# A change to a kernel

A Trainium2 kernel in Tile for eight cores. Each change is traced through the code before it is run; then its result is given, and at the end why.

## The inputs

From the reference program:

~~~python
D_MODEL = 1024
BATCH = 1
SEQ = 256
DEPTH = 2
CONV_WIDTH = 512
CONV_HEADS = 8
CONV_HEAD_DIM = CONV_WIDTH // CONV_HEADS
CONV_K = 3
GMLP_WIDTH = 512
GMLP_HEADS = 4
GMLP_HEAD_DIM = GMLP_WIDTH // GMLP_HEADS
CHUNK = 128
MIX_WIDTH = CONV_WIDTH + GMLP_WIDTH
IN_PROJ_WIDTH = 3 * CONV_WIDTH + 2 * GMLP_WIDTH
D_FF_DENSE = 2816
N_EXPERTS = 8
TOP_K = 2
D_FF_EXPERT = 3584
N_DENSE = (DEPTH + 1) // 2
N_MOE = DEPTH // 2
ALPHA = (2 * DEPTH) ** 0.25
BETA = (8 * DEPTH) ** -0.25
LN_EPS = 1e-5
RMS_EPS = 1e-6
kernel_name = "hybrid_conv_sgu_moe_deepnorm"
_drawn_inputs = setup_float32
def setup_float32(seed: int = 0) -> dict:
    key = jax.random.key(0)
    ks = jax.random.split(key, 24)
    n = jax.random.normal
    f32 = jnp.float32
    return {
        "x": n(ks[0], (BATCH, SEQ, D_MODEL), f32),
        "w_in": n(ks[1], (DEPTH, D_MODEL, IN_PROJ_WIDTH), f32) * D_MODEL ** -0.5,
        "conv_w": n(ks[2], (DEPTH, CONV_K, CONV_WIDTH), f32) * CONV_K ** -0.5,
        "v_g": 1.0 + 0.01 * n(ks[3], (DEPTH, GMLP_WIDTH), f32),
        "v_b": 0.01 * n(ks[4], (DEPTH, GMLP_WIDTH), f32),
        "w_s": n(ks[5], (DEPTH, GMLP_HEADS, CHUNK, CHUNK), f32) * CHUNK ** -0.5,
        "b_s": 1.0 + 0.01 * n(ks[6], (DEPTH, GMLP_HEADS, CHUNK), f32),
        "out_g": 1.0 + 0.01 * n(ks[7], (DEPTH, MIX_WIDTH), f32),
        "w_out": n(ks[8], (DEPTH, MIX_WIDTH, D_MODEL), f32) * (BETA * MIX_WIDTH ** -0.5),
        "ln1_g": 1.0 + 0.01 * n(ks[9], (DEPTH, D_MODEL), f32),
        "ln1_b": 0.01 * n(ks[10], (DEPTH, D_MODEL), f32),
        "ln2_g": 1.0 + 0.01 * n(ks[11], (DEPTH, D_MODEL), f32),
        "ln2_b": 0.01 * n(ks[12], (DEPTH, D_MODEL), f32),
        "w_gate": n(ks[13], (N_DENSE, D_MODEL, D_FF_DENSE), f32) * D_MODEL ** -0.5,
        "w_up": n(ks[14], (N_DENSE, D_MODEL, D_FF_DENSE), f32) * D_MODEL ** -0.5,
        "w_down": n(ks[15], (N_DENSE, D_FF_DENSE, D_MODEL), f32) * (BETA * D_FF_DENSE ** -0.5),
        "w_router": n(ks[16], (N_MOE, D_MODEL, N_EXPERTS), f32) * D_MODEL ** -0.5,
        "we_gate": n(ks[17], (N_MOE, N_EXPERTS, D_MODEL, D_FF_EXPERT), f32) * D_MODEL ** -0.5,
        "we_up": n(ks[18], (N_MOE, N_EXPERTS, D_MODEL, D_FF_EXPERT), f32) * D_MODEL ** -0.5,
        "we_down": n(ks[19], (N_MOE, N_EXPERTS, D_FF_EXPERT, D_MODEL), f32) * (BETA * D_FF_EXPERT ** -0.5),
    }
def setup_float32(seed=0):
    import zlib
    import numpy as np
    out = dict(_drawn_inputs(seed))
    spreads = {}
    factors = {'v_g': 8.0,
     'v_b': 8.0,
     'b_s': 8.0,
     'out_g': 8.0,
     'ln1_g': 3.076,
     'ln1_b': 2.963,
     'ln2_g': 3.458,
     'ln2_b': 3.134}
    for name, (base, spread) in spreads.items():
        noise = np.random.default_rng([zlib.crc32(name.encode()), seed]).standard_normal(out[name].shape)
        drawn = base * np.exp(spread * noise) if base else spread * noise
        out[name] = __import__('jax').numpy.asarray(drawn.astype(out[name].dtype))
    for name, factor in factors.items():
        out[name] = (out[name] * factor).astype(out[name].dtype)
    return out
def setup_inputs():
    return {k: jnp.asarray(v).astype(jnp.bfloat16) for k, v in setup_float32(0).items()}
~~~

## The kernel

This version passes the check below. Parts that the changes do not touch are left out, as marked.

~~~python
import concourse.bass as bass
import concourse.tile as tile
from concourse import mybir
BF = mybir.dt.bfloat16
F32 = mybir.dt.float32
I32 = mybir.dt.int32
ALU = mybir.AluOpType
ACT = mybir.ActivationFunctionType
AX = mybir.AxisListType
G8 = [list(range(8))]
CORES = ("core_a", "core_b", "hbm")
PAIRS = ("core_a", "core_b")
# ... lines 13 to 20 left out
        "v_g": (None, PAIRS),
        "v_b": (None, PAIRS),
        "w_s": (None, PAIRS, None, None),
        "b_s": (None, PAIRS, None),
        "w_out": (None, None, CORES),
        "w_gate": (None, None, CORES),
        "w_up": (None, None, CORES),
        "w_down": (None, CORES, None),
        "we_gate": (None, PAIRS, None, "hbm"),
        "we_up": (None, PAIRS, None, "hbm"),
        "we_down": (None, PAIRS, "hbm", None),
    }
def order(tc, i, after, what):
    tc.add_manual_dep(i.ins, after.ins.name,
                      mybir.DependencyInfo(mybir.DependencyClass.NoSync, mybir.DependencyReason.DATA), reason=what)
class InOrder:
    def __init__(self, tc, engine):
        self.tc, self.engine, self.last = tc, engine, None
    def chain(self, i):
        if self.last is not None:
            order(self.tc, i, self.last, "program order")
        self.last = i
        return i
# ... lines 44 to 49 stand in the diff
        self.V = InOrder(tc, tc.nc.vector)
        self.S = InOrder(tc, tc.nc.scalar)
        self.T = InOrder(tc, tc.nc.tensor)
        self.prev = []
    def bulk(self, dst, src, window):
        i = self.tc.nc.sync.dma_start(out=dst, in_=src)
        if len(self.prev) >= window:
            self.tc.add_manual_dep(
                i.ins, self.prev[-window].ins.name,
                mybir.DependencyInfo(mybir.DependencyClass.Sync, mybir.DependencyReason.DATA),
                reason="window of weight loads")
        self.prev.append(i)
def load_small(tc, k, ins, pid):
    nc = tc.nc
    W = k.wp
    a = nc.scalar
    grp = pid // 2
    st = k.stage = W.tile([128, 128], BF, name="stage")
    k.V.memset(st[:], 0.0)
    for i, nm in enumerate(["ln1_g", "ln1_b", "ln2_g", "ln2_b"]):
        a.dma_start(out=st[i * 16:(i + 1) * 16, :], in_=ins[nm].rearrange("l (dt p) -> (l dt) p", p=128))
    a.dma_start(out=st[64:70, :], in_=ins["conv_w"].rearrange("l k n -> (l k) n"))
    a.dma_start(out=st[70:72, :], in_=ins["v_g"][:, :])
# ... lines 73 to 81 left out
def load_all(tc, k, ins, pid):
    nc = tc.nc
    W = k.wp
# ... lines 85 to 90 left out
    def mixer_w(l, groups, window):
# ... lines 92 to 94 left out
        src = ins["w_in"][l].rearrange("(kt p) (g n) -> p kt g n", p=128, n=512)
        for g in groups:
            k.bulk(w[:, :, g, :], src[:, :, g, bass.ds(grp * 128, 128)], window)
    def mixer_wo(l):
        w = W.tile([128, 8, 128], BF, name=f"wo{l}")
        k.bulk(w[:], ins["w_out"][l].rearrange("(kt p) d -> p kt d", p=128), 2)
# ... lines 101 to 103 left out
    k.wg = W.tile([128, 8, 352], BF, name="wg")
    k.wu = W.tile([128, 8, 352], BF, name="wu")
    for t, nm in ((k.wg, "w_gate"), (k.wu, "w_up")):
        src = ins[nm][0].rearrange("(kt p) f -> p kt f", p=128)
        for hf in range(2):
            k.bulk(t[:, hf * 4:hf * 4 + 4, :], src[:, hf * 4:hf * 4 + 4, :], 2)
    k.wd = W.tile([128, 3, 1024], BF, name="wd")
    for f, n in enumerate(FD):
        k.bulk(k.wd[0:n, f, :], ins["w_down"][0, f * 128:f * 128 + n], 2)
    mixer_w(1, (4, 3, 1, 2, 0), 2)
    mixer_wo(1)
    k.wr = W.tile([128, 8, 8], BF, name="wr")
    k.bulk(k.wr[:], ins["w_router"][0].rearrange("(dt p) e -> p dt e", p=128), 2)
    k.gbrow = W.tile([128, 1024], BF, name="gbrow")
    nc.gpsimd.memset(k.gbrow[:], 0.0)
    k.bulk(k.gbrow[0:1, :], ins["ln1_g"][1:2, :], 2)
    k.bulk(k.gbrow[32:33, :], ins["ln1_b"][1:2, :], 2)
def load_experts(tc, k, ins):
    gsrc = ins["we_gate"][0].rearrange("e (kt p) f -> e p kt f", p=128)
    usrc = ins["we_up"][0].rearrange("e (kt p) f -> e p kt f", p=128)
    esrc = ins["we_down"][0].rearrange("e (ft p) d -> e p ft d", p=128)
    k.eg, k.eu, k.ed = [], [], []
    def slots():
# ... lines 127 to 133 stand in the diff
            for i in range(n):
                yield t[:, i, :]
        while True:
            yield k.ep.tile([128, 2048], BF, name="ew")[:]
    free = slots()
    n = 0
    yield
    for j in range(14):
# ... lines 142 to 148 stand in the diff
    for j in range(14):
        t = next(free).rearrange("p (a d) -> p a d", a=2)
        for hf in range(2):
            k.bulk(t[:, hf, :], esrc[j // 7, :, (j % 7) * 2 + hf, :], 5)
        k.ed.append(t)
        yield
def eye(nc, k, t, n):
    k.V.memset(t[:], 1.0)
    nc.gpsimd.affine_select(out=t[:], in_=t[:], pattern=[[1, n]], compare_op=ALU.is_equal,
                            fill=0.0, base=0, channel_multiplier=-1)
def consts(tc, k):
    nc = tc.nc
    C = k.cp
    V = k.V
    k.ident = C.tile([128, 128], BF, name="ident")
    eye(nc, k, k.ident, 128)
    k.identf = C.tile([128, 128], F32, name="identf")
    V.tensor_copy(k.identf[:], k.ident[:])
    io = C.tile([128, 256], F32, name="iota")
    nc.gpsimd.iota(out=io[:], pattern=[[1, 256]], base=0, channel_multiplier=0, allow_small_or_imprecise_dtypes=True)
    k.iota = io
    k.nf = C.tile([128, 1], F32, name="nf")
    V.tensor_copy(k.nf[:], io[:, bass.ds(k.pid % 2, 1)])
# ... lines 172 to 179 left out
    for i, off in enumerate((2, -126)):
        nc.gpsimd.affine_select(out=k.idw[:, i, :], in_=k.idw[:, i, :], pattern=[[1, 130]], compare_op=ALU.is_equal,
                                fill=0.0, base=-off, channel_multiplier=-1)
# ... lines 183 to 214 left out
    ps = k.ps.tile([128, 128], BF, name="bank")
# ... lines 216 to 253 left out
def start_x(tc, k):
    nc = tc.nc
    xg = k.act.tile([128, 8, 1, 258], BF, name="xg0")
    nc.gpsimd.memset(xg[:, :, :, 0:2], 0.0)
    for n in range(2):
        ps = k.ps.tile([128, 8, 128], BF, name="bank")
        for dt in range(8):
            k.T.transpose(ps[:, dt, :], k.x_tm[:, n, dt * 128:(dt + 1) * 128], k.ident[:])
        dst = xg[:, :, 0, 2 + n * 128:2 + (n + 1) * 128]
        k.V.tensor_copy(dst, ps[:])
    k.xg = xg
    k.xs = k.act.tile([128, 256], F32, name="xs")
    k.V.tensor_copy(k.xs[:], xg[:, bass.ds(k.pid, 1), 0, 2:258].rearrange("p o t -> p (o t)"))
def rank2_rows(tc, k, lhs_gb, w_of, n, name):
    ps = k.ps.tile([33, n], F32, name="bank")
# ... lines 269 to 271 left out
    k.S.copy(t[:], ps[:])
# ... lines 273 to 275 left out
    ps = k.ps.tile([128, 6, 33], F32, name="bank")
# ... lines 277 to 284 left out
    k.V.tensor_scalar(out=k.nc_f[:], in0=ps[:, :, 0], scalar1=-1.0, scalar2=None, op0=ALU.mult)
    k.V.tensor_copy(k.e_f[:], ps[:, :, 32])
def rep_rows(tc, k, row, n, name):
    nc = tc.nc
    ps = k.ps.tile([128, 2, n], F32, name="bank")
    for i in range(2):
        k.T.matmul(ps[:, i, :], lhsT=k.sel2[:, i, :], rhs=row[:], start=True, stop=True)
    t = k.cp.tile([128, 2, n], F32, name=name)
    k.V.tensor_copy(t[:], ps[:])
    return t
def pre_rows(tc, k):
    w = k.win[1]
    k.ce_p = rank2_rows(tc, k, k.gb[1, 0], lambda kt: w[:, kt, 0:4, :].rearrange("p g n -> p (g n)"), 512, "ce_p")
    k.ce_v = rank2_rows(tc, k, k.gb[1, 0], lambda kt: w[:, kt, 4, :], 128, "ce_v")
    k.ce_r = rank2_rows(tc, k, k.gb[0, 1], lambda kt: k.wr[:, kt, :], 8, "ce_r")
def pre_rep(tc, k):
    V = k.V
    k.ceV = rep_rows(tc, k, k.ce_v, 128, "ceV")
    k.ceB = rep_rows(tc, k, k.ce_r, 8, "ceB")
    k.lnwr = k.cp.tile([128, 9], F32, name="lnwr")
    V.tensor_copy(k.lnwr[:, 0:1], k.lnw[:])
    V.tensor_scalar(out=k.lnwr[:, 1:9], in0=k.wr[:, bass.ds(k.pid, 1), :].rearrange("p o e -> p (o e)"),
                    scalar1=own_g(k, 0, 1), scalar2=None, op0=ALU.mult)
def mixer(tc, k, l, cc, sems, gap=lambda: None):
# ... lines 309 to 314 stand in the diff
    first = l == 0
    s_v, s_c, s_s = sems
    n0 = k.n0
    def proj(ps, g, width):
        off = n0 if width == 130 else n0 + 2
        i = 0
        for a in range(hl):
            for kt in range(8):
                mm(ps, lhsT=w[:, kt, g, :], rhs=xg[:, kt, a, bass.ds(off, width)], start=i == 0 and g in (3, 1),
                   stop=first and i == 8 * hl - 1, skip_group_check=True)
                i += 1
    pv = k.ps.tile([128, 128], F32, name="bank")
    i = 0
    for a in range(hl):
# ... lines 329 to 335 stand in the diff
    else:
        token_stats(tc, k, False)
# ... lines 338 to 362 stand in the diff
        V.reduce_sum(out=tot[:], in_=sta[:].rearrange("p (h n) f -> p n f h", n=2)[:, bass.ds(k.n, 1), :, :]
                     .rearrange("p o f h -> p (o f) h"), axis=AX.X)
        mu = A.tile([128, 1], F32, name="vmu")
        V.tensor_scalar(out=mu[:], in0=tot[:, 0:1], scalar1=1.0 / 512, scalar2=None, op0=ALU.mult)
        nv = A.tile([128, 1], F32, name="vnv")
        V.scalar_tensor_tensor(out=nv[:], in0=tot[:, 0:1], scalar=mu[:], in1=tot[:, 1:2], op0=ALU.mult, op1=ALU.subtract)
# ... lines 369 to 375 stand in the diff
        V.tensor_scalar(out=t0[:], in0=hp[:, 0:128], scalar1=k.par[:, cw:cw + 1], scalar2=None, op0=ALU.mult)
        for j in (1, 2):
            V.scalar_tensor_tensor(out=t0[:], in0=hp[:, j:j + 128], scalar=k.par[:, cw + j:cw + j + 1],
                                   in1=t0[:], op0=ALU.mult, op1=ALU.add)
    if first:
        params(tc, k)
        proj(pu[:, 0, :], 3, 128)
        k.S.activation(u[:], pu[:, 0, :], ACT.Gelu)
# ... lines 384 to 390 stand in the diff
        V.tensor_mul(hp[:], c_sb[:], pch[:, 1, :])
        conv_taps()
        proj(pu[:, 1, :], 0, 128)
        V.tensor_mul(y[:, 0, :], pu[:, 1, :], t0[:])
    else:
        proj(pu[:, 0, :], 3, 128)
        proj(pch[:, 0, :], 1, 130)
        proj(pch[:, 1, :], 2, 130)
        dg = A.tile([128, 3, 130], F32, name="dgw")
        V.tensor_mul(dg[:], k.idw[:, 0, :].unsqueeze(1).broadcast_to([128, 3, 130]),
                     own[:, 0:3].unsqueeze(2).broadcast_to([128, 3, 130]))
        V.tensor_mul(dg[:, :, 0:2], k.idw[:, 1, 0:2].unsqueeze(1).broadcast_to([128, 3, 2]),
                     own[:, 3:6].unsqueeze(2).broadcast_to([128, 3, 2]))
# ... lines 404 to 419 stand in the diff
        rank2(pch[:, 1, :], 2, 130)
        proj(pu[:, 1, :], 0, 128)
# ... lines 422 to 442 stand in the diff
           skip_group_check=True)
        k.S.activation(rr[:, i, :], pss[:, i, :], ACT.Ln, bias=k.eps_rms[:])
        k.S.activation(rr[:, i, :], rr[:, i, :], ACT.Exp, scale=-0.5)
    def share(i, sem):
        yn = A.tile([128, 2, 128], BF, name=f"yn{i}")
        V.scalar_tensor_tensor(out=yf[:, i, :], in0=y[:, i, :], scalar=k.par[:, 72 + 2 * l + i:73 + 2 * l + i],
                               in1=rr[:, i, :], op0=ALU.mult, op1=ALU.mult)
        V.tensor_copy(yn[:, 0, :], yf[:, i, :])
        V.tensor_sub(yn[:, 1, :], yf[:, i, :], yn[:, 0, :])
        ya = k.d[f"ya{i}"]
        inc = cc.remote_dma_broadcast_einops(ya[:], yn[:], remote_sem=sem, repeat="R p h t -> S p R h t")
# ... lines 454 to 460 stand in the diff
    rms(1)
    ys = share(1, s_s)
    pm = k.ps.tile([128, 256], F32, name="bank")
    def contract(i, ya):
        v = ya[:].rearrange("p (j n) h t -> p j h n t", n=2)
        for j in range(4):
            for a in range(2):
                mm(pm[:].rearrange("p (n t) -> p n t", n=2), lhsT=k.wo[l][:, i * 4 + j, :], rhs=v[:, j, a],
                   start=i == 0 and j == 0 and a == 0, stop=i == 1 and j == 3 and a == 1)
    gap()
    contract(0, yc)
    contract(1, ys)
    return pm
def send_z(tc, k, pm, a, l, route=False):
    nc = tc.nc
    A = k.act
    V = k.V
    if route:
        xg = A.tile([128, 8, 256], BF, name="xg")
        dst, pat, w = xg[:], "R p t -> S p R t", 10
    else:
        xg = A.tile([128, 8, 2, 258], BF, name="xg")
        nc.gpsimd.memset(xg[:, :, :, 0:2], 0.0)
        dst, pat, w = xg[:, :, :, 2:258], "R p h t -> S p R h t", 2
    sta = A.tile([128, 8, 2 * w], F32, name=f"zsta{w}")
    with tc.collective(replica_groups=G8, shared_outs=[dst, sta[:]], sems=2) as cc:
        s_z, s_t = cc.sems
        z = A.tile([128, 256], F32, name="zown")
        V.scalar_tensor_tensor(out=z[:], in0=k.xs[:], scalar=ALPHA, in1=pm, op0=ALU.mult, op1=ALU.add)
# ... lines 490 to 497 left out
        inc = cc.remote_dma_broadcast_einops(dst, mine[:, 0, :] if route else mine[:], remote_sem=s_z, repeat=pat)
        cc.wait_inc(s_z, inc, acquire=[dst])
        k.xg = xg
# ... lines 501 to 509 left out
        inc = cc.remote_dma_broadcast_einops(sta[:], st[:], remote_sem=s_t, repeat="R p f -> S p R f")
        cc.wait_inc(s_t, inc, acquire=[sta[:]])
# ... lines 512 to 514 left out
    A = k.act
    V = k.V
    half = A.tile([128, n], I32, name=f"nr_h{n}")
    V.tensor_scalar(out=half[:], in0=var[:].bitcast(I32), scalar1=1, scalar2=None, op0=ALU.arith_shift_right)
    g = A.tile([128, n], I32, name=f"nr_g{n}")
    V.tensor_scalar(out=g[:], in0=half[:], scalar1=-1.0, scalar2=float(0x5F3759DF), op0=ALU.mult, op1=ALU.add)
# ... lines 521 to 524 left out
        V.scalar_tensor_tensor(out=t[:], in0=t[:], scalar=-0.5, in1=var[:], op0=ALU.mult, op1=ALU.mult)
        V.scalar_tensor_tensor(out=out[:], in0=t[:], scalar=1.5, in1=y, op0=ALU.add, op1=ALU.mult)
        y = out[:]
def token_stats(tc, k, on_act):
    nc = tc.nc
    A = k.act
    V = k.V
    w = k.zsta.shape[2] // 2
    tot = A.tile([128, 2, w], F32, name=f"ztot{w}")
    V.reduce_sum(out=tot[:].rearrange("p n i -> p (n i)"), in_=k.zsta[:].rearrange("p r f -> p f r"), axis=AX.X)
# ... lines 535 to 537 left out
    V.tensor_scalar(out=k.nmu[:], in0=k.mu, scalar1=-1.0, scalar2=None, op0=ALU.mult)
# ... lines 539 to 541 left out
    V.scalar_tensor_tensor(out=var[:], in0=tot[:, :, w - 1], scalar=LN_EPS, in1=m2[:], op0=ALU.add, op1=ALU.subtract)
# ... lines 543 to 555 left out
        k.V.tensor_scalar(out=dg[:, n, :], in0=k.identf[:], scalar1=what[:, n:n + 1], scalar2=None, op0=ALU.mult)
    ps = k.ps.tile([128, 256], F32, name="bank")
    k.T.matmul(ps[:], lhsT=k.onesf[:], rhs=dg[:].rearrange("p n t -> p (n t)"), start=True, stop=True)
    return ps
def ln_rows(tc, k):
    A = k.act
    V = k.V
# ... lines 563 to 565 left out
    k.S.copy(k.mu_rep[:], pmu[:])
    pr = replicate(tc, k, k.rs, "rs")
    k.S.copy(k.rs_rep[:], pr[:])
def own_slice(tc, k, a, l):
    nc = tc.nc
    A = k.act
    V = k.V
# ... lines 573 to 576 left out
    V.tensor_scalar(out=xs[:], in0=t[:], scalar1=own_g(k, a, l), scalar2=own_b(k, a, l), op0=ALU.mult, op1=ALU.add)
    k.xs = xs
def dense_ffn(tc, k):
    nc = tc.nc
    A = k.act
    V = k.V
    mm = k.T.matmul
    hs = []
    tmp = A.tile([128, 4096], BF, name="ffn")
# ... lines 586 to 588 left out
    def gate_up(f):
        n = FD[f]
        pg = k.ps.tile([128, 2, 256], F32, name="bank")
        for a, w in ((0, k.wg), (1, k.wu)):
            for i in range(16):
                mm(pg[0:n, a, :], lhsT=w[:, i % 8, f * 128:f * 128 + n], rhs=k.xg[:, i % 8, i // 8, 2:258],
                   start=i == 0, stop=i == 15)
        return pg
    def hidden(f, pg):
        n = FD[f]
        t, sg, hf = t_f, sg_f, hf_f
# ... lines 600 to 605 left out
        V.scalar_tensor_tensor(out=hf[0:n, :], in0=t[0:n, 1, :], scalar=k.e_f[0:n, f * 2 + 1:f * 2 + 2], in1=sg[0:n, :],
                               op0=ALU.add, op1=ALU.mult)
        h = tmp[:, 2048 + f * 512:2560 + f * 512].rearrange("p (a t) -> p a t", a=2)
        k.S.copy(h[0:n, 0, :], hf[0:n, :])
        V.tensor_sub(h[0:n, 1, :], hf[0:n, :], h[0:n, 0, :])
# ... lines 611 to 621 left out
    send = A.tile([128, 2, 8, 128], F32, name="fsend")
    recv = A.tile([128, 2, 8, 128], F32, name="frecv")
    pm = A.tile([128, 256], F32, name="pm")
    def down(f, half):
        n = FD[f]
        cols = slice(0, 256) if half is None else slice(half * 128, half * 128 + 128)
        for dt in range(8):
            for a in range(2):
                mm(k.acc[dt // 2][:, dt % 2, cols], lhsT=k.wd[0:n, f, dt * 128:(dt + 1) * 128], rhs=hs[f][0:n, a, cols],
                   start=f == 0 and a == 0 and dt % 2 == 0, stop=f == 2 and a == 1, skip_group_check=True)
    with tc.collective(replica_groups=G8, shared_outs=[recv[:]], sems=2) as cc:
        down(0, None)
        down(1, None)
        for half in range(2):
            down(2, half)
            for j in range(4):
                dst = send[:, half, 2 * j:2 * j + 2, :]
                src = k.acc[j][:, :, half * 128:half * 128 + 128]
                if j % 2 == 0:
                    V.tensor_copy(dst, src)
                else:
                    k.S.copy(dst, src)
            inc = cc.remote_dma_broadcast_einops(recv[:, half], send[:, half].rearrange("p s t -> p (s t)"),
                                                 remote_sem=cc.sems[half], rearrange="R p (S f) -> S p R f")
            cc.wait_inc(cc.sems[half], inc, acquire=[recv[:, half]])
# ... lines 647 to 649 left out
        V.reduce_sum(out=pm[:, half * 128:half * 128 + 128], in_=recv[:, half].rearrange("p r t -> p t r"), axis=AX.X)
    return pm
def route(tc, k):
    nc = tc.nc
    A = k.act
    V = k.V
    mm = k.T.matmul
    pgs = k.pgs = [k.ps.tile([128, 2, 256], F32, name="bank") for j in range(4)]
    for t in pgs:
        mm(t[:].rearrange("p a c -> p (a c)"), lhsT=k.onesb[0:1, :], rhs=k.zero[:], start=True, stop=True)
    zt = []
    for n in range(2):
        for hf in range(2):
            ps = k.acc[n * 2 + hf][:].rearrange("p a c -> p (a c)")
            for dt in range(4):
                mm(ps[:, dt * 128:(dt + 1) * 128], lhsT=k.xg[:, hf * 4 + dt, n * 128:(n + 1) * 128], rhs=k.ident[:],
# ... lines 666 to 671 left out
    mx = A.tile([128, 2, 8], F32, name="mx")
    ix = A.tile([128, 2, 8], mybir.dt.uint32, name="ix")
    for n in range(2):
        V.scalar_tensor_tensor(out=lg[:, n, :], in0=k.ceB[:, 0, :], scalar=k.nmu[:, n:n + 1], in1=k.tot[:, n, 1:9],
                               op0=ALU.mult, op1=ALU.add)
    for n in range(2):
        V.scalar_tensor_tensor(out=lg[:, n, :], in0=lg[:, n, :], scalar=k.rs[:, n:n + 1], in1=k.ceB[:, 1, :],
                               op0=ALU.mult, op1=ALU.add)
    pst = pgs[0][0:33, 0, :].rearrange("p (n t) -> p n t", n=2)
    for n in range(2):
        mm(pst[:, n, :], lhsT=k.stg[:, n, :], rhs=k.identf[:], start=True, stop=True, skip_group_check=True)
    k.S.copy(k.rows2[0:33], pst)
    for n in range(2):
        for hf in range(2):
            mm(zt[n * 2 + hf], lhsT=k.rows2[:, n, :], rhs=k.gbrow[:, hf * 512:(hf + 1) * 512], start=False, stop=True,
               skip_group_check=True)
    late = A.tile([128, 2, 2048], BF, name="fsend")
    ztm = late[:, 0].rearrange("p (n d) -> p n d", n=2)
    for n in range(2):
        for hf in range(2):
            k.S.activation(ztm[:, n, hf * 512:(hf + 1) * 512], zt[n * 2 + hf], ACT.Identity, scale=k.rs[:, n:n + 1])
    k.S.preload_act_table(ACT.Silu)
    for n in range(2):
        V.max(out=mx[:, n, :], in_=lg[:, n, :])
    for n in range(2):
        V.max_index(out=ix[:, n, :], in_max=mx[:, n, :], in_values=lg[:, n, :])
    m = A.tile([128, 2, 2, 2], F32, name="selm")
    for e in range(2):
        V.tensor_scalar(out=m[:, :, :, e], in0=ix[:, :, 0:2], scalar1=k.pidf[:, e:e + 1], scalar2=None, op0=ALU.is_equal)
    selb = A.tile([128, 2, 2], BF, name="selb")
    V.tensor_add(selb[:], m[:, :, 0, :], m[:, :, 1, :])
    sel = A.tile([128, 2, 2], F32, name="sel")
    V.tensor_add(sel[:], m[:, :, 0, :], m[:, :, 1, :])
    pp = pgs[1][:, 0, 0:6].rearrange("p (i e) -> p i e", e=2)
    mm(pp[:, 2, :], lhsT=k.onesb[:], rhs=selb[:, 0, :], start=True, stop=False, skip_group_check=True)
    mm(pp[:, 2, :], lhsT=k.onesb[:], rhs=selb[:, 1, :], start=False, stop=True, skip_group_check=True)
    mm(pp[:, 0, :], lhsT=k.tri[:], rhs=selb[:, 0, :], start=True, stop=True, skip_group_check=True)
    mm(pp[:, 1, :], lhsT=k.tri[:], rhs=selb[:, 1, :], start=True, stop=False, skip_group_check=True)
    mm(pp[:, 1, :], lhsT=k.onesb[:], rhs=selb[:, 0, :], start=False, stop=True, skip_group_check=True)
    cnt = A.tile([1, 2], I32, name="cnt")
    V.tensor_scalar(out=cnt[:], in0=pp[0:1, 2, :], scalar1=1.0, scalar2=None, op0=ALU.max)
    pos = A.tile([128, 2, 2], F32, name="pos")
    V.tensor_copy(pos[:], pp[:, 0:2, :])
    G = A.tile([128, 2, 2, 256], BF, name="G")
    def onehot(e):
        for n in range(2):
            V.tensor_scalar(out=G[:, e, n, :], in0=k.iota[:], scalar1=pos[:, n, e:e + 1], scalar2=sel[:, n, e:e + 1],
                            op0=ALU.is_equal, op1=ALU.mult)
    onehot(0)
    (ld,), cns = nc.values_load_multi_w_load_instructions(cnt[0:1, 0:2], engines=[mybir.EngineType.PE], min_val=1, max_val=256)
    k.T.chain(ld)
    regs = []
    for e in range(2):
        regs.append(nc.tensor.shape_register(e))
        k.T.move_shape([regs[e]], [[(1, cns[e])]])
    def mmn(e, out, lhsT, rhs, **kw):
        k.T.matmul(out.shape_from_register(regs[e]), lhsT=lhsT, rhs=rhs.shape_from_register(regs[e]), **kw)
    k.mmn = mmn
    k.xe = [late[:, 1].rearrange("p (dt c) -> p dt c", dt=8)]
    def gather(e, banks):
        for j in range(4):
            ps = banks[j]
            for i in range(2):
                dt = j * 2 + i
                for n in range(2):
                    mmn(e, ps[:, i, :], ztm[:, n, dt * 128:(dt + 1) * 128], G[:, e, n, :], start=i == 0 and n == 0, stop=n == 1,
                        skip_group_check=True)
            if j % 2 == 0:
                V.tensor_copy(k.xe[e][:, j * 2:j * 2 + 2, :], ps[:])
            else:
# ... lines 742 to 749 stand in the diff
    d = A.tile([128, 2], F32, name="rd")
    V.tensor_sub(d[:], k.mx[:, :, 0], k.mx[:, :, 1])
    th = A.tile([128, 2], F32, name="rth")
    k.S.activation(th[:], d[:], ACT.Tanh, scale=0.5)
    sg = A.tile([128, 2, 2], F32, name="rsg")
    V.tensor_sub(sg[:], k.m[:, :, 0, :], k.m[:, :, 1, :])
    V.tensor_mul(sg[:], sg[:], th[:].unsqueeze(2).broadcast_to([128, 2, 2]))
    V.tensor_add(sg[:], sg[:], k.sel[:])
    gate = A.tile([128, 2, 2], F32, name="gate")
    V.tensor_scalar(out=gate[:], in0=sg[:], scalar1=0.5, scalar2=None, op0=ALU.mult)
    for e in range(2):
        for n in range(2):
            V.tensor_scalar(out=k.G[:, e, n, :], in0=k.G[:, e, n, :], scalar1=gate[:, n, e:e + 1], scalar2=None, op0=ALU.mult)
def spill_sizes(tc, k):
    nc = tc.nc
    V = k.V
    big = k.act.tile([1, 2], I32, name="big")
    V.tensor_tensor(out=big[:, 0:1], in0=k.cnt[:, 0:1], in1=k.cnt[:, 1:2], op=ALU.max)
# ... lines 768 to 782 stand in the diff
        for c in range(2):
            for n in range(2):
                k.T.transpose(k.ps_scat[:, e, c, n, :], k.G[:, e, n, c * 128:(c + 1) * 128], k.ident[:])
def scatter_copy(tc, k):
    k.scat = k.act.tile([128, 2, 2, 2, 128], BF, name="S")
    k.V.tensor_copy(k.scat[:], k.ps_scat)
def moe(tc, k, mid):
    A = k.act
    V = k.V
    hbuf = []
    for name, shape, n in (("wg", [128, 11, 256], 11), ("wu", [128, 11, 256], 11), ("wd", [128, 12, 256], 6)):
        t = k.wp.tile(shape, BF, name=name)
        hbuf += [t[:, i, :] for i in range(n)]
    for i in range(2 * FT):
        e, pg = i // FT, k.pgs[i % 4]
        for a, w in ((0, k.eg), (1, k.eu)):
            for kt in range(8):
                k.mmn(e, pg[:, a, :], w[i // 2][:, kt, (i % 2) * 128:(i % 2) * 128 + 128], k.xe[e][:, kt, :],
                      start=kt == 0, stop=kt == 7)
        sg = A.tile([128, 256], F32, name="esg", bufs=2)
        k.S.activation(sg[:], pg[:, 0, :], ACT.Silu)
        V.tensor_mul(hbuf[i], sg[:], pg[:, 1, :])
        if i in mid:
            mid[i]()
    k.S.preload_act_table_set(LNEXP)
    return hbuf
def moe_down(tc, k, hbuf, at):
    k.acc8 = k.acc + k.pgs
    def one(i, q, j):
        w = k.ed[i // 2][:, i % 2, :].rearrange("p (d q) -> p q d", q=4)
        e = i // FT
        k.mmn(e, k.acc8[q * 2 + j][:, e, :], w[:, q, j * 128:(j + 1) * 128], hbuf[i], start=i == 0, stop=i % FT == FT - 1,
              skip_group_check=True)
    for i in range(2 * FT - LASTF):
# ... lines 817 to 819 left out
    for q in range(4):
        for i in range(LASTF):
            at(q, i * 2)
            for j in range(2):
                one(2 * FT - LASTF + i, q, j)
def own_diag(tc, k):
    k.dgo = [k.act.tile([128, 2, 128], F32, name="dg_" + nm) for nm in ("mu", "rs")]
    for i, c in enumerate((own_g(k, 0, 1), own_b(k, 0, 1), own_g(k, 1, 1), own_b(k, 1, 1))):
        k.V.tensor_scalar(out=k.dgo[i // 2][:, i % 2, :], in0=k.identf[:], scalar1=c, scalar2=None, op0=ALU.mult)
def own_mm(tc, k):
    for i in range(2):
        k.T.matmul(k.acc[1][:, i, :], lhsT=k.onesf[:], rhs=k.dgo[i][:].rearrange("p a b -> p (a b)"), start=i == 0, stop=True,
                   skip_group_check=True)
    k.p2 = k.acc[1][:].rearrange("p a (b c) -> p (a b) c", b=2)
    k.ps_x = k.acc[2][:, 0, :].rearrange("p (n t) -> p n t", n=2)
    for n in range(2):
        k.T.transpose(k.ps_x[:, n, :], k.z[:, n * 128:(n + 1) * 128], k.identf[:])
def own_tm(tc, k):
    A = k.act
    V = k.V
    k.gbo = A.tile([128, 4, 128], F32, name="gbo")
    k.S.copy(k.gbo[:], k.p2)
    x = k.xtm = A.tile([128, 2, 128], F32, name="xtm")
    ars = A.tile([128, 2], F32, name="ars")
    V.tensor_scalar(out=ars[:], in0=k.rs[:], scalar1=ALPHA, scalar2=None, op0=ALU.mult)
    for n in range(2):
        V.tensor_scalar(out=x[:, n, :], in0=k.ps_x[:, n, :], scalar1=k.mu[:, n:n + 1], scalar2=ars[:, n:n + 1],
                        op0=ALU.subtract, op1=ALU.mult)
    V.tensor_mul(x[:], x[:], k.gbo[:, 0, :].unsqueeze(1).broadcast_to([128, 2, 128]))
    V.scalar_tensor_tensor(out=x[:], in0=k.gbo[:, 1, :].unsqueeze(1).broadcast_to([128, 2, 128]), scalar=ALPHA, in1=x[:],
                           op0=ALU.mult, op1=ALU.add)
def tail_copy(tc, k, q):
# ... lines 852 to 861 stand in the diff
        for e in range(2):
            ps = k.acc8[q * 2 + c][:, e, :]
            for j in range(2):
                src = k.yT[:, q * 2 + j, e, c * 128:(c + 1) * 128]
                dst, idn = ps[:, j * 128:(j + 1) * 128], k.ident[:]
                if c:
                    dst, idn = dst.shape_from_register(k.r128), idn.shape_from_register(k.r128)
                k.T.matmul(dst, lhsT=src, rhs=idn, start=e == 0 and j == 0, stop=True, skip_group_check=True)
    V.tensor_copy(k.ytm[:, 0, 0, q, :], k.acc8[q * 2][:, 0, :])
    k.S.copy(k.ytm[:, 1, 0, q, :], k.acc8[q * 2][:, 1, :])
    for e in range(2):
        k.S.activation(k.ytm[:, e, 1, q, :].shape_from_register(k.a256), k.acc8[q * 2 + 1][:, e, :].shape_from_register(k.a256),
                       ACT.Copy)
def tail_send(tc, k, q, cc):
    ps = k.acc8[q * 2]
    for n in range(2):
        for c in range(2):
            for e in range(2):
                dst, src = ps[:, n, :], k.ytm[:, e, c, q, :]
                if c:
                    dst, src = dst.shape_from_register(k.r256), src.shape_from_register(k.r256)
                k.T.matmul(dst, lhsT=k.scat[:, e, c, n, :], rhs=src, start=n == 0 and c == 0 and e == 0, stop=c == 1 and e == 1,
                           skip_group_check=True)
    for n in range(2):
        dst = k.send2[:, q, :, n, :]
        src = ps[:, n, :].rearrange("p (r d) -> p r d", r=8)
        if n == 0:
            k.V.tensor_copy(dst, src)
        else:
            k.S.copy(dst, src)
    recv = k.trecv[:, q]
    inc = cc.remote_dma_broadcast_einops(recv, k.send2[:, q].rearrange("p r n d -> p (r n d)"), remote_sem=cc.sems[q],
                                         rearrange="R p (S f) -> S p R f")
    cc.wait_inc(cc.sems[q], inc, acquire=[recv])
def tail_sum(tc, k, q):
    ps = k.acc8[q * 2 + 1][:, 0, 0:64].rearrange("p (n d) -> p n d", n=2)
    for r in range(8):
        k.T.matmul(ps.rearrange("p n d -> p (n d)"), lhsT=k.ident[:], rhs=k.trecv[:, q, r], start=r == 0, stop=r == 7)
    h = slice(q, 128, 4)
    k.V.tensor_add(k.zt[:, :, h], k.xtm[:, :, h], ps)
    for n in range(2):
        k.S.activation(k.zt2[:, n, h], k.zt[:, n, h], ACT.Square, accum_out=k.fst[:, q * 4 + 2 + n:q * 4 + 3 + n])
    k.V.reduce_sum(out=k.fst[:, q * 4:q * 4 + 2], in_=k.zt[:, :, h], axis=AX.X)
def finish(tc, k, out, down):
    nc = tc.nc
    A = k.act
    V = k.V
    k.trecv = A.tile([128, 4, 8, 64], BF, name="ya1")
    sta = A.tile([128, 8, 16], F32, name="fsta")
    allo = A.tile([128, 2, 8, 128], BF, name="ya0")
    k.zt = A.tile([128, 2, 128], F32, name="zown")
    k.zt2 = A.tile([128, 2, 128], F32, name="z2")
# ... lines 914 to 929 stand in the diff
            tail_sum(tc, k, q)
        inc = cc.remote_dma_broadcast_einops(sta[:], st[:], remote_sem=cc.sems[4], repeat="R p f -> S p R f")
        cc.wait_inc(cc.sems[4], inc, acquire=[sta[:]])
        z = k.zt
        V.tensor_mul(z[:], z[:], k.gbo[:, 2, :].unsqueeze(1).broadcast_to([128, 2, 128]))
        tot = A.tile([128, 4], F32, name="ftot")
        V.reduce_sum(out=tot[:], in_=sta[:].rearrange("p r (q f) -> p f (r q)", q=4), axis=AX.X)
        m2 = A.tile([128, 2], F32, name="fm2")
        V.scalar_tensor_tensor(out=m2[:], in0=tot[:, 0:2], scalar=2.0 ** -20, in1=tot[:, 0:2], op0=ALU.mult, op1=ALU.mult)
        mu = A.tile([128, 2], F32, name="fmu")
        V.tensor_scalar(out=mu[:], in0=tot[:, 0:2], scalar1=-1.0 / 1024, scalar2=None, op0=ALU.mult)
        rs = A.tile([128, 2], F32, name="frs")
        V.scalar_tensor_tensor(out=rs[:], in0=tot[:, 2:4], scalar=1.0 / 1024, in1=m2[:], op0=ALU.mult, op1=ALU.subtract)
        k.S.activation(rs[:], rs[:], ACT.Ln, bias=k.eps_ln[:])
        k.S.activation(rs[:], rs[:], ACT.Exp, scale=-0.5)
        for n in range(2):
            V.scalar_tensor_tensor(out=z[:, n, :], in0=k.gbo[:, 2, :], scalar=mu[:, n:n + 1], in1=z[:, n, :],
                                   op0=ALU.mult, op1=ALU.add)
        for n in range(2):
            ob = A.tile([128, 128], BF, name=f"ob{n}")
            V.scalar_tensor_tensor(out=ob[:], in0=z[:, n, :], scalar=rs[:, n:n + 1], in1=k.gbo[:, 3, :],
                                   op0=ALU.mult, op1=ALU.add)
            inc = cc.remote_dma_broadcast_einops(allo[:, n], ob[:], remote_sem=cc.sems[5 + n], repeat="R p d -> S p R d")
            cc.wait_inc(cc.sems[5 + n], inc, acquire=[allo[:, n]])
    for n, q in ((0, nc.sync), (1, nc.scalar)):
        q.dma_start(out=out[0, n * 128:(n + 1) * 128, :], in_=allo[:, n].rearrange("p r d -> p (r d)"))
def mix_block(tc, k, l, gap):
    A = k.act
# ... lines 958 to 960 left out
    with tc.collective(replica_groups=G8, shared_outs=[t[:] for t in d.values()], sems=3) as cc:
        pm = mixer(tc, k, l, cc, cc.sems, gap)
    return pm
def kernel(tc, ins, outs):
# ... lines 965 to 968 left out
    k.n0 = (pid % 2) * 128
    with (
        tc.sbuf_pool(name="wp", bufs=1) as k.wp,
        tc.sbuf_pool(name="cp", bufs=1) as k.cp,
        tc.sbuf_pool(name="act", bufs=1) as k.act,
        tc.sbuf_pool(name="ep", bufs=EP) as k.ep,
        tc.psum_pool(name="pacc", bufs=1) as pacc,
        tc.psum_pool(name="ps", bufs=4) as k.ps,
    ):
        k.acc = [pacc.tile([128, 2, 256], F32, name=f"acc{j}") for j in range(4)]
        load_small(tc, k, ins, pid)
        load_all(tc, k, ins, pid)
        k.S.preload_act_table(ACT.Gelu)
        consts(tc, k)
        start_x(tc, k)
        loads = load_experts(tc, k, ins)
        def load(n):
            for _ in range(n):
                next(loads)
        load(EP + 1)
        pm = mix_block(tc, k, 0, lambda: None)
        load(4)
        send_z(tc, k, pm[:], 0, 0)
        pre_ffn(tc, k)
        pm = dense_ffn(tc, k)
        load(4)
        send_z(tc, k, pm[:], 1, 0)
        pre_rep(tc, k)
        def gap():
            own_slice(tc, k, 1, 0)
        pm = mix_block(tc, k, 1, gap)
        load(4)
        send_z(tc, k, pm[:], 0, 1, True)
# ... lines 1002 to 1013 stand in the diff
~~~

## The check

Each version is built for the chip and then run in the instruction-level simulator with its race detector on. The run must end, and the outputs must be finite and agree with the reference within bounds. A version can fail by a data race, a semaphore race, a deadlock, NaN or inf, wrong values, a read of memory that it has not written, or a refusal by the build. The simulator fills memory that was never written with NaN and refuses most reads of bytes that still belong to an earlier tile. Tile gives a tile its slot at its first write; tiles of one tag take their slots in the order in which the code first writes them, while other ready work may be reordered; a deadlock over slots is found when the kernel is built.

## Change 1, to the kernel above

~~~diff
--- before.py
+++ after.py
@@ -44,6 +44,16 @@
     def __getattr__(self, name):
         f = getattr(self.engine, name)
         return lambda *a, **kw: self.chain(f(*a, **kw))
+class Arena:
+    def __init__(self, t):
+        self.t, self.off = t[:].rearrange("p a b -> p (a b)"), 0
+    def f32(self, *shape):
+        n = 1
+        for d in shape:
+            n *= d
+        v = self.t[:, self.off:self.off + 2 * n].bitcast(F32)
+        self.off += 2 * n
+        return v if len(shape) == 1 else v.rearrange("p (a b) -> p a b", a=shape[0])
 class K:
     def __init__(self, tc):
         self.tc = tc
@@ -127,7 +137,7 @@
         for _ in range(EP):
             yield k.ep.tile([128, 2048], BF, name="ew")[:]
         for pool, name, n in ((k.wp, "win0", 2), (k.wp, "x_tm", 1), (k.act, "xg0", 1), (k.act, "ffn", 2), (k.act, "frecv", 2),
-                              (k.wp, "win1", 2), (k.act, "ya0", 1), (k.act, "ya1", 1), (k.act, "xg", 1)):
+                              (k.wp, "win1", 2), (k.act, "ya0", 1), (k.act, "ya1", 1), (k.act, "arena", 3), (k.act, "xg", 1)):
             t = pool.tile([128, 2 if name == "xg" else n, 2048], BF, name=name)
             if name == "xg":
                 k.xe.append(t[:, 1, :].rearrange("p (dt c) -> p dt c", dt=8))
@@ -142,7 +152,7 @@
         for lst, src in ((k.eg, gsrc), (k.eu, usrc)):
             t = next(free).rearrange("p (kt f) -> p kt f", kt=8)
             for hf in range(4):
-                k.bulk(t[:, hf * 2:(hf + 1) * 2, :], src[j // 7, :, hf * 2:(hf + 1) * 2, (j % 7) * 256:(j % 7 + 1) * 256], 5 if n < EP + 8 else 8)
+                k.bulk(t[:, hf * 2:(hf + 1) * 2, :], src[j // 7, :, hf * 2:(hf + 1) * 2, (j % 7) * 256:(j % 7 + 1) * 256], 4 if n < 30 else 8)
             lst.append(t)
             n += 1
             yield
@@ -309,6 +319,7 @@
     nc = tc.nc
     A = k.act
     V = k.V
+    k.ar = Arena(A.tile([128, 3, 2048], BF, name="arena"))
     xg, w = k.xg, k.win[l]
     hl = xg.shape[2]
     mm = k.T.matmul
@@ -329,7 +340,7 @@
         for kt in range(8):
             mm(pv[:], lhsT=xg[:, kt, a, bass.ds(n0 + 2, 128)], rhs=w[:, kt, 4, :], start=i == 0, stop=i == 8 * hl - 1)
             i += 1
-    gv = A.tile([128, 128], F32, name="gv")
+    gv = k.ar.f32(128)
     st = A.tile([128, 2], F32, name="vst")
     if first:
         gin = pv[:]
@@ -338,25 +349,25 @@
         own = A.tile([128, 6], F32, name="own_s")
         for i, what in ((0, k.nmu), (2, k.rs), (1, k.sd)):
             V.tensor_copy(own[:, i:i + 1], what[:, bass.ds(k.n, 1)])
-        gt = A.tile([128, 128], F32, name="gt")
+        gt = k.ar.f32(128)
         V.scalar_tensor_tensor(out=gt[:], in0=k.ceV[:, 0, :], scalar=own[:, 0:1], in1=pv[:], op0=ALU.mult, op1=ALU.add)
         V.scalar_tensor_tensor(out=gt[:], in0=gt[:], scalar=own[:, 2:3], in1=k.ceV[:, 1, :], op0=ALU.mult, op1=ALU.add)
         for i, what in enumerate((k.nmu, k.sd, k.rs)):
             V.tensor_mul(own[:, 3 + i:4 + i], what[:, 0:1], k.nf[:])
         gin = gt[:]
     k.S.activation(gv[:], gin, ACT.Gelu, accum_out=st[:, 0:1])
-    gv2 = A.tile([128, 128], F32, name="gv2")
+    gv2 = k.ar.f32(128)
     k.S.activation(gv2[:], gv[:], ACT.Square, accum_out=st[:, 1:2])
     sta = k.d["vsta"]
     inc = cc.remote_dma_broadcast_einops(sta[:], st[:], remote_sem=s_v, repeat="R p f -> S p R f")
     cc.wait_inc(s_v, inc, acquire=[sta[:]])
     pu = k.ps.tile([128, 2, 128], F32, name="bank")
     pch = k.ps.tile([128, 2, 130], F32, name="bank")
-    u = A.tile([128, 128], F32, name="u")
-    y = A.tile([128, 2, 128], F32, name="y")
-    hp = A.tile([128, 130], F32, name="hp")
+    u = k.ar.f32(128)
+    y = k.ar.f32(2, 128)
+    hp = k.ar.f32(130)
     cw = 64 + l * 3
-    t0 = A.tile([128, 128], F32, name="cv")
+    t0 = k.ar.f32(128)
     pz = k.ps.tile([128, 128], F32, name="bank")
     def v_norm():
         tot = A.tile([128, 2], F32, name="vtot")
@@ -369,7 +380,7 @@
         V.tensor_scalar(out=nv[:], in0=nv[:], scalar1=-1.0 / 512, scalar2=LN_EPS, op0=ALU.mult, op1=ALU.add)
         rs = A.tile([128, 1], F32, name="vrs")
         rsqrt(tc, k, nv, rs, 1)
-        vn = A.tile([128, 128], F32, name="vn")
+        vn = k.ar.f32(128)
         V.tensor_scalar(out=vn[:], in0=gv[:], scalar1=mu[:], scalar2=rs[:], op0=ALU.subtract, op1=ALU.mult)
         mm(pz[:], lhsT=vn[:], rhs=k.wct[:, l, :], start=True, stop=True)
     def conv_taps():
@@ -384,7 +395,7 @@
         k.S.preload_act_table_set(LNEXP)
         params2(tc, k)
         proj(pch[:, 0, :], 1, 130)
-        c_sb = A.tile([128, 130], F32, name="c_sb")
+        c_sb = k.ar.f32(130)
         V.tensor_copy(c_sb[:], pch[:, 0, :])
         proj(pch[:, 1, :], 2, 130)
         v_norm()
@@ -404,16 +415,16 @@
         prow = k.acc[0][0:33, 0, 0:130]
         mm(prow, lhsT=k.sel33[:, 0, :], rhs=dg[:, 0, :], start=True, stop=False)
         mm(prow, lhsT=k.sel33[:, 1, :], rhs=dg[:, 1, :], start=False, stop=True)
-        rows = A.tile([33, 130], F32, name="rows")
-        V.tensor_copy(rows[:], prow)
+        rows = k.ar.f32(130)
+        V.tensor_copy(rows[0:33, :], prow)
         prw = k.acc[1][:, 0, 0:130]
         mm(prw, lhsT=k.onesf[:], rhs=dg[:, 2, :], start=True, stop=True)
-        rw = A.tile([128, 130], F32, name="rw")
-        rw2 = A.tile([128, 130], F32, name="rw2")
+        rw = k.ar.f32(130)
+        rw2 = k.ar.f32(130)
         V.tensor_copy(rw[:], prw)
         k.S.activation(rw2[:], prw, ACT.Square)
         def rank2(ps, g, width):
-            mm(ps, lhsT=k.ce_p[:, g * 128:(g + 1) * 128], rhs=rows[:, 130 - width:130], start=False, stop=True,
+            mm(ps, lhsT=k.ce_p[:, g * 128:(g + 1) * 128], rhs=rows[0:33, 130 - width:130], start=False, stop=True,
                skip_group_check=True)
         rank2(pu[:, 0, :], 3, 128)
         rank2(pch[:, 0, :], 1, 130)
@@ -422,21 +433,21 @@
         rank2(pu[:, 1, :], 0, 128)
         v_norm()
         ln_rows(tc, k)
-        ut = A.tile([128, 128], F32, name="ut")
+        ut = k.ar.f32(128)
         V.tensor_mul(ut[:], pu[:, 0, :], rw[:, 2:130])
         k.S.activation(u[:], ut[:], ACT.Gelu)
         k.S.preload_act_table_set(LNEXP)
-        c_sb = A.tile([128, 130], F32, name="c_sb")
+        c_sb = k.ar.f32(130)
         V.tensor_mul(c_sb[:], pch[:, 0, :], rw2[:])
         V.tensor_mul(hp[:], c_sb[:], pch[:, 1, :])
         conv_taps()
-        b_sb = A.tile([128, 128], F32, name="b_sb")
+        b_sb = k.ar.f32(128)
         V.tensor_mul(b_sb[:], pu[:, 1, :], rw[:, 2:130])
         V.tensor_mul(y[:, 0, :], b_sb[:], t0[:])
-    y2 = A.tile([128, 2, 128], F32, name="y2")
+    y2 = k.ar.f32(2, 128)
     pss = k.ps.tile([128, 2, 128], F32, name="bank")
-    rr = A.tile([128, 2, 128], F32, name="rr")
-    yf = A.tile([128, 2, 128], F32, name="yf")
+    rr = k.ar.f32(2, 128)
+    yf = k.ar.f32(2, 128)
     def rms(i):
         V.tensor_mul(y2[:, i, :], y[:, i, :], y[:, i, :])
         mm(pss[:, i, :], lhsT=(k.rms_c if i == 0 else k.rms_s)[:], rhs=y2[:, i, :], start=True, stop=True,
@@ -454,7 +465,7 @@
         cc.wait_inc(sem, inc, acquire=[ya[:]])
         return ya
     rms(0)
-    zz = A.tile([128, 128], F32, name="z")
+    zz = k.ar.f32(128)
     V.scalar_tensor_tensor(out=zz[:], in0=pz[:], scalar=k.par[:, 70 + l:71 + l], in1=k.zb[l][:], op0=ALU.mult, op1=ALU.add)
     V.tensor_mul(y[:, 1, :], zz[:], u[:])
     yc = share(0, s_c)
@@ -742,8 +753,10 @@
                 k.S.copy(k.xe[e][:, j * 2:j * 2 + 2, :], ps[:])
     gather(0, pgs)
     onehot(1)
+    k.cnt = cnt
+    spill_sizes(tc, k)
     k.gather1 = lambda: gather(1, k.acc)
-    k.G, k.cnt, k.mx, k.m, k.sel = G, cnt, mx, m, sel
+    k.G, k.mx, k.m, k.sel = G, mx, m, sel
 def scatter_gates(tc, k):
     A = k.act
     V = k.V
@@ -768,15 +781,21 @@
     V.tensor_scalar(out=big[:, 0:1], in0=big[:, 0:1], scalar1=128.5, scalar2=None, op0=ALU.is_gt)
     V.tensor_scalar(out=big[:, 1:2], in0=big[:, 0:1], scalar1=255.0, scalar2=1.0, op0=ALU.mult, op1=ALU.add)
     V.tensor_scalar(out=big[:, 0:1], in0=big[:, 0:1], scalar1=127.0, scalar2=1.0, op0=ALU.mult, op1=ALU.add)
+    k.big = big
+def spill_regs(tc, k):
+    nc = tc.nc
+    big = k.big
     (ld,), (n1, n2) = nc.values_load_multi_w_load_instructions(big[0:1, 0:2], engines=[mybir.EngineType.PE], min_val=1, max_val=256)
     k.T.chain(ld)
     k.r128, k.r256 = nc.tensor.shape_register(2), nc.tensor.shape_register(3)
     k.T.move_shape([k.r128], [[(1, n1)]])
     k.T.move_shape([k.r256], [[(1, n2)]])
-    (ld,), (_, n3) = nc.values_load_multi_w_load_instructions(big[0:1, 0:2], engines=[mybir.EngineType.Activation], min_val=1, max_val=256)
+    (ld,), (n0, n3) = nc.values_load_multi_w_load_instructions(big[0:1, 0:2], engines=[mybir.EngineType.Activation], min_val=1, max_val=256)
     k.S.chain(ld)
     k.a256 = nc.scalar.shape_register(0)
     k.S.move_shape([k.a256], [[(1, n3)]])
+    k.a128 = nc.scalar.shape_register(1)
+    k.S.move_shape([k.a128], [[(256, 2), (1, n0)]])
 def scatter_matrix(tc, k):
     k.ps_scat = k.acc[0][:].rearrange("p a c -> p (a c)").bitcast(BF).rearrange("p (e c n t) -> p e c n t", e=2, c=2, n=2)
     for e in range(2):
@@ -852,10 +871,13 @@
     if q == 0:
         k.yT = k.act.tile([128, 8, 2, 256], BF, name="frecv")
         k.ytm = k.act.tile([128, 2, 2, 4, 256], BF, name="ffn")
-        k.send2 = k.act.tile([128, 4, 8, 2, 32], BF, name="send2")
+        k.send2 = k.act.tile([128, 2, 4, 8, 2, 32], BF, name="fsend")[:, 0]
         tc.nc.gpsimd.memset(k.ytm[:, :, 1], 0.0)
-    k.V.tensor_copy(k.yT[:, q * 2], k.acc8[q * 2][:])
-    k.S.copy(k.yT[:, q * 2 + 1], k.acc8[q * 2 + 1][:])
+    k.V.tensor_copy(k.yT[:, q * 2, :, 0:128], k.acc8[q * 2][:, :, 0:128])
+    k.S.copy(k.yT[:, q * 2 + 1, :, 0:128], k.acc8[q * 2 + 1][:, :, 0:128])
+    for j in range(2):
+        k.S.activation(k.yT[:, q * 2 + j, :, 128:256].shape_from_register(k.a128),
+                       k.acc8[q * 2 + j][:, :, 128:256].shape_from_register(k.a128), ACT.Copy)
 def tail_turn(tc, k, q):
     V = k.V
     for c in range(2):
@@ -914,16 +936,15 @@
     st = k.fst = A.tile([128, 16], F32, name="fst")
     with tc.collective(replica_groups=G8, shared_outs=[k.trecv[:], sta[:], allo[:]], sems=7) as cc:
         def at(q, i):
-            if q == 0:
-                return
-            if i == 0:
+            if q > 0 and i == 0:
                 tail_copy(tc, k, q - 1)
-            if i == 8:
+            if q > 0 and i == 18:
                 tail_turn(tc, k, q - 1)
-            if i == 16:
-                tail_send(tc, k, q - 1, cc)
+            if q > 1 and i == 6:
+                tail_send(tc, k, q - 2, cc)
         down(at)
         tail_copy(tc, k, 3)
+        tail_send(tc, k, 2, cc)
         tail_turn(tc, k, 3)
         tail_send(tc, k, 3, cc)
         for q in range(4):
@@ -1002,12 +1023,9 @@
         route(tc, k)
         for _ in loads:
             pass
-        def mids():
-            scatter_gates(tc, k)
-            spill_sizes(tc, k)
-        hbuf = moe(tc, k, {3: k.gather1, 9: mids, 15: lambda: scatter_matrix(tc, k), 17: lambda: scatter_copy(tc, k),
+        hbuf = moe(tc, k, {3: k.gather1, 7: lambda: scatter_gates(tc, k), 12: lambda: spill_regs(tc, k), 15: lambda: scatter_matrix(tc, k), 17: lambda: scatter_copy(tc, k),
                            18: lambda: own_diag(tc, k), 20: lambda: own_mm(tc, k), 23: lambda: own_tm(tc, k)})
         finish(tc, k, outs[0], lambda at: moe_down(tc, k, hbuf, at))
 LNEXP = "natural_log_exp_and_others"
-EP = 14
-LASTF = 10
+EP = 15
+LASTF = 14
~~~

### Trace

1. Hunks in order.
 - `Arena`: fp32 views cut from a bf16 tile, 2 bf16 per fp32.
 - `slots()`: adds tag `arena` (3 slots).
 - Load window 5/8 becomes 4 (`n < 30`).
 - `mixer`: the tiles `gv, gt, gv2, u, y, hp, cv, vn, c_sb, rows, rw, rw2, ut, b_sb, y2, rr, yf, z` become arena views.
 - `route`: calls `spill_sizes`; the register loads move to `spill_regs`, which adds ACT register `a128`.
 - `tail_copy`: `send2` moves to tag `fsend`; columns 128:256 of `yT` are copied with a register-held count.
 - `finish`: `tail_turn` at i = 18, `tail_send` one group later.
 - `mids` is split over i = 7 and i = 12; `EP` 15; `LASTF` 14.

2. Arena capacity. The tile holds 3 × 2048 bf16 = 3072 fp32 per partition. Layer 1 takes nine views of 128 (gv, gt, gv2, u, cv, vn, ut, b_sb, z) = 1152, four of 256 (y, y2, rr, yf) = 1024, and five of 130 (hp, rows, rw, rw2, c_sb) = 650. That is 2826 ≤ 3072. Layer 0 takes 2052. No view overlaps another, since `self.off += 2 * n` runs for each. Offsets are even in bf16, so each view keeps the 4-byte element alignment that the Trainium skill's SBUF page asks for.

3. Is every view written before it is read? `rows` is now 128 partitions high, with only `rows[0:33, :]` written. Its reader is `rhs=rows[0:33, 130 - width:130]`, inside that range. `hp`, `t0`, `u` and `y` keep their previous writers. Closed.

4. Slots of `arena`. First writes in code order are mixer 0, mixer 1, then the expert weights. `load(EP + 1)` spends one step on the bare `yield` and loads 15 tiles, all in `ep`. The three `load(4)` calls take tiles 15–18 (win0, x_tm, xg0), 19–22 (ffn, frecv) and 23–26 (win1, ya0, ya1). These positions match the earlier code. Tiles 27–29 (arena) and 30 (xg) come in `for _ in loads` after `route`, when both mixers have been written. Tile 27 is `eu[13]`; 28 and 29 are `ed[0]` and `ed[1]`.
 Tiles 31–41 reuse `ep` slots 0–10, which hold up to `eg[5]`, last read at i = 11. No wait runs backwards. `k.xe.append` still follows the creation of `k.xe` in `route`.

5. Space. The arena adds 12288 bytes; the removed tiles give back 2826 × 4 = 11304 and `send2` 4096; one more `ep` buffer costs 4096. Net growth is about 1 KiB, and the total cannot be formed with pools in left-out lines.

6. `spill_sizes` inside `route`: `k.cnt = cnt` stands just before the call, and `cnt` is written by the earlier `V.tensor_scalar`. `big` is complete before `spill_regs` at i = 12. PE registers 2 and 3 are set there and first used in the tail. Closed.

7. `scatter_gates` at i = 7 scales `G` in place. `gather1` reads `G` at i = 3 and `scatter_matrix` at i = 15, so the program order is right.

8. Tail order. With `LASTF = 14`, `at(q, i * 2)` receives 0, 2, …, 26, so both 6 and 18 occur.
 - q = 1: copy 0, turn 0.
 - q = 2: copy 1, send 0 at 6, turn 1 at 18.
 - q = 3: copy 2, send 1, turn 2.
 - After the loop: copy 3, send 2, turn 3, send 3.
 Each group is copied, turned and sent once, in that order. The banks are `acc8[2q]` and `acc8[2q+1]`, disjoint from those of the group being accumulated. In `moe_down` the first phase covers i = 0–13 (expert 0) and the last covers 14–27, so group q-1 is complete when it is copied.

9. `send2` on `fsend`: [128, 2, 4, 8, 2, 32] bf16 is 8192 bytes, the size of `late`. The last readers of `late` are gather 1 and the expert 0 matmuls, all before the tail. `tail_send` writes all of `send2[:, q]` before its broadcast: both n, all r and d. Closed.

10. Register `a128`. `big[0]` is 127·b + 1 and `big[1]` is 255·b + 1, where b says that the larger of the two counts exceeds 128.5. Hence `n0` is 1 or 128. `[(256, 2), (1, n0)]` steps 256 elements over e in both operands: `yT[:, r, :, 128:256]` has row step 256, and so has the bank view. Addresses are right. With b = 0 the ACT copy writes only column 128 for each e.

11. Who writes columns 129:256 of `yT` when b = 0? The new writers are `k.V.tensor_copy(k.yT[:, q * 2, :, 0:128], …)`, its ACT twin for `q * 2 + 1`, and the register-counted copy. The only memset in `tail_copy` is on `k.ytm[:, :, 1]`, a different tile. Nothing printed writes yT 129:256 in that case. The deleted lines copied the whole `acc8[...][:]`, so those columns used to be filled.

12. Who reads them? `tail_turn` with c = 1 has `src = k.yT[:, q * 2 + j, e, c * 128:(c + 1) * 128]` and passes `lhsT=src`. The shape register `r128` is applied only to `dst` and `idn`, the output and moving operand. The stationary operand stays 128 columns wide. In `lhsT.T @ rhs`, columns of `lhsT` become output partitions, so a moving count of 1 shortens the d axis but still loads columns 128–255 of `yT`. The read therefore covers 127 columns per e that nothing wrote under this tile.

13. Does b = 0 really occur? There are 256 tokens and two experts per token, so 512 selections over eight experts. Four experts above 128 would need at least 516, so at most three exceed 128. They lie in at most three of the four core pairs, leaving at least one pair with b = 0. On its two cores the unwritten read happens whatever the router draws.

14. What lies there? `yT` takes tag `frecv`, whose previous tile held expert weights (tiles 21 and 22). Its 8 × 2 × 256 × 2 = 8192 bytes coincide with that tile's 8192. Bytes not rewritten still belong to the earlier tile, and the simulator refuses such a read. Could the zeros in `scat` make it harmless? They act only after the read, in `tail_send`. Even with NaN there, the identity product would spread it, and 0 × NaN would carry it on.

15. Weighing. The arena, the slots, the tail order and the `send2` move close. The fault in steps 11–14 is certain on at least two cores on every schedule, and is first met at `tail_turn(tc, k, 0)`, q = 1, i = 18, at the first c = 1 matmul. The forecast is a refused read of bytes not written by `yT`; NaN is the lesser alternative if the old ownership is not seen. The remaining uncertainty is space and the build's acceptance of a two-dimensional count register on ACT, on which the Trainium skill does not say.

Verdict before the run: it reads memory that it has not written, or goes out of bounds (chance of passing: 8 in 100).

### Result

The version read memory that it had not written, or went out of bounds.

~~~text
concourse.bass_interp.WorkerFailure: Worker process crashed during simulation: 1 (exit code 1), 2 (exit code 1), 3 (exit code 1), 4 (exit code 1), 5 (exit code 1), 6 (exit code 1), 7 (exit code 1), 8 (exit code 1)
Worker 1 raised RuntimeError: Attempt to read data for sbuf tensor frecv_2167 (id: 242) accessed memory that's potentially conflicting with
- frecv_870 (line 141, id: 113)
~~~

## Trying a fix

Steps 11 to 14 found it. `frecv_2167` is `yT`; `frecv_870`, line 141, is the expert-weight tile made in `slots()`. `lhsT=src` reads all of columns 128:256. The repair must initialise them under the new tile, as the memset on `ytm` does, keeping the counted copy.

~~~diff
--- before.py
+++ after.py
@@ -873,4 +873,5 @@
         k.ytm = k.act.tile([128, 2, 2, 4, 256], BF, name="ffn")
         k.send2 = k.act.tile([128, 2, 4, 8, 2, 32], BF, name="fsend")[:, 0]
+        tc.nc.gpsimd.memset(k.yT[:, :, :, 128:256], 0.0)
         tc.nc.gpsimd.memset(k.ytm[:, :, 1], 0.0)
     k.V.tensor_copy(k.yT[:, q * 2, :, 0:128], k.acc8[q * 2][:, :, 0:128])
~~~

The memset writes the upper half of all eight rows and both experts before any counted copy, so the stationary read finds owned, finite bytes; the copies then overwrite column 128 or all 128. No space is added, and the weights in that slot are last read in `moe`, before the tail. What remains is a second fault hidden behind the first, mainly in the two-dimensional count register on ACT. Chance of passing: 87 in 100.

The patched version passed the check.

The pass confirms that the read of columns 129:256 of `yT`, which still belonged to the earlier tile, was the only fault this check met, and that the other hunks stand together, though none was tested alone; the patched version was not run on a chip. The memset cures the read without taking back the counted copy. By the printed code it changes no output, because what is turned from those columns meets zero rows of `scat` in `tail_send`; what it quiets is the check. `ytm` already had its own memset, and `scat` is written whole.

## Why change 1 failed

The rule is the simulator's: most reads, this matmul's included, may not touch bytes owned by an earlier tile. The passing kernel copied whole banks, as in `k.yT[:, q * 2]`, so every byte was written.

On a chip the stale bytes are finite bf16 weights. The identity product stays finite, and the rows of `scat` for unused slots are zero, so 0 times finite adds nothing. By the code only the checker objects; the lines that build `k.tri` are left out, and no run shows it.

The trace in hindsight. Steps 10 to 12 decided it, and step 14 named the old owner. Recounted, these hold: 2826 fp32 of 3072 in the arena, 2052 in layer 0, net growth 984 bytes before padding, and four experts above 128 needing 516 of 512.

The first run settles two doubts of step 15, space and the build's acceptance of the two-dimensional ACT count register; the pass adds that the outputs stay within the bounds. That all eight workers crashed, and that the memset alone made the version pass, shows that no core had more than 128 tokens for an expert, and so none ran the copy with a count of 128. Step 14's NaN path did not occur. All eight workers crashed, where step 13 guarantees only two cores: b = 0 held on every pair, and step 13 gives only the minimum.

To carry over. When a full copy is narrowed to a register-held count, check that each later read, a matmul's stationary operand included, covers only elements that the copy at its smallest count or another write to the same tile has written; a count on the moving operand and output does not narrow it.
